# A change to a kernel

A Trainium2 kernel in raw Bass. Each change is traced through the code before it is run; then its result is given, and at the end why.

## The inputs

From the reference program:

~~~python
D_MODEL = 1024
BATCH = 1
SEQ = 256
DEPTH = 2
DEC_BATCH = 8
DEC_SEQ = 4
PAST_LEN = 1024
PAGE_SIZE = 128
HEAD_DIM = 64
H_FOX = 4
H_DIL = 4
H_DELTA = 8
W_FOX = H_FOX * HEAD_DIM
W_DIL = H_DIL * HEAD_DIM
W_DELTA = H_DELTA * HEAD_DIM
FOX_QBLK = 128
FOX_FORGET_BIAS = (2.0, 5.0, 8.0, 11.0)
DIL_PATTERNS = ((128, 1), (512, 4), (2048, 16))
DIL_WIN_MAX = 2048
DELTA_CHUNK = 64
CONV_W = 4
CONV_CH = 3 * W_DELTA
IN_SIZES = (3 * W_FOX, H_FOX, 3 * W_DIL, CONV_CH, H_DELTA, H_DELTA, W_DELTA)
IN_WIDTH = 3 * W_FOX + H_FOX + 3 * W_DIL + CONV_CH + 2 * H_DELTA + W_DELTA
PEER_HEADS = 8
PEER_NKEYS = 128
PEER_EXPERTS = PEER_NKEYS * PEER_NKEYS
PEER_QDIM = 256
PEER_HALF = PEER_QDIM // 2
PEER_TOPK = 16
PEER_TOK_BLK = 256
NORM_EPS = 1e-6
L2_EPS = 1e-6
NEG_INF = -1e30
kernel_name = 'hymba_fox_dilated_gdn_peer_step'
~~~

The reference program's inputs, by name, type and shape:

~~~text
x_prompt: float32 [1, 256, 1024]
x_sample: float32 [8, 4, 1024]
cache_fox_kv: float32 [2, 80, 128, 2, 4, 64]
cache_fox_logf: float32 [2, 80, 128, 4]
cache_dil_kv: float32 [2, 8, 1024, 2, 4, 64]
state_delta: float32 [2, 8, 8, 64, 64]
state_conv: float32 [2, 8, 3, 1536]
page_table: int32 [8, 8]
norm_mix: float32 [2, 1024]
w_in: float32 [2, 1024, 3604]
b_fox_f: float32 [2, 4]
conv_w: float32 [2, 4, 1536]
a_log: float32 [2, 8]
dt_bias: float32 [2, 8]
delta_norm: float32 [2, 64]
w_out: float32 [2, 1024, 1024]
norm_ffn: float32 [2, 1024]
peer_wq: float32 [2, 1024, 2048]
peer_keys: float32 [2, 8, 2, 128, 128]
peer_u: float32 [2, 16384, 1024]
peer_v: float32 [2, 16384, 1024]
norm_final: float32 [1024]
~~~

## The kernel

This version passes the check below. Parts that the changes do not touch are left out, as marked.

~~~python
from contextlib import ExitStack
import numpy as np
import concourse.bass as bass
from concourse import mybir
from concourse.alu_op_type import AluOpType as ALU
F32 = mybir.dt.float32
U32 = mybir.dt.uint32
I32 = mybir.dt.int32
ACT = mybir.ActivationFunctionType
AX = mybir.AxisListType
P = 128
D = 1024
DC = D // P
SEQ = 256
B = 8
T = 4
NS = B * T
N = SEQ + NS
# ... lines 19 to 25 left out
NH = 8
EPS = 1e-6
NEG = -1e30
TILES = [(0, 128), (128, 128), (256, 32)]
SLOPES = [2.0 ** (-8.0 * (h + 1) / 4) for h in range(4)]
DILK = 5
TOPK = 16
EXPERTS = 16384
UNITS = [(0, h) for h in range(NH)] + [(1, h) for h in range(NH - 1)] + [(2, 0), (2, 1), (1, NH - 1)]
NU, NV, ND = 7, 7, 8
NUNITS = len(UNITS)
ROWS = NUNITS * TOPK
ADDED = [ROWS - TOPK + k for k in range(1, TOPK, 2)]
SUMMED = [i for i in range(ROWS) if i not in ADDED]
FIRST_SLOT, LAST_SLOT = 1, (UNITS.index((2, 0)) - 3) * TOPK - 1
def sample_stages():
    names = ["gcs", "gcs_r", "rows", "dec_r", "tr_r", "kk", "kk_r", "p1", "p1_r", "p2", "p2_r", "dt", "dt_r", "wT",
             "wT_r", "sp0", "sp1"]
    names += [f"vn{h}" for h in range(NH)] + ["vn_r"] + [f"oo{h}" for h in range(NH)]
    names += [f"sc{j}" for j in range(4)] + [f"ad{h}" for h in range(NH)]
    names += ["no0", "no1", "no2", "no3", "oT", "oT_r", "lf", "lf_r", "lf2", "lf3"]
    for g in range(2):
        names += [f"q{g}"] + [f"k{g}.{p}" for p in range(4 * B + 2)] + [f"e{g}.{j}" for j in range(3)]
# ... lines 49 to 56 stand in the diff
def chunk_time(c, stage):
    return 10 * (17 + 3 * c + stage)
def norm_time(t, stage):
# ... lines 60 to 64 left out
    while any(d is not None for d in due):
# ... lines 66 to 74 left out
def shape_constants():
# ... lines 76 to 128 left out
    for part in (keep, mix | smix):
        at = 0
# ... lines 131 to 135 left out
class Banks:
    def __init__(self, filled, drained, psum):
        self.filled, self.drained, self.psum = filled, drained, psum
        self.at, self.uses, self.where, self.among = 0, [0] * 8, {}, tuple(range(8))
    def plan(self, name, i, n=1, banks=None):
        got = []
        if banks is None:
            banks = [self.among[(self.at + m) % len(self.among)] for m in range(n)]
            self.at += n
        for b in banks:
            got.append((b, self.uses[b]))
            self.uses[b] += 1
        self.where[(name, i)] = got
    def ap(self, name, i=0, k=0):
        return self.psum[:, self.where[(name, i)][k][0], :]
    def full_sem(self, name, i=0, k=0):
        return self.filled[self.where[(name, i)][k][0]]
    def out_sem(self, name, i=0, k=0):
        return self.drained[self.where[(name, i)][k][0]]
    def wait_free(self, eng, l, name, i=0, k=0):
        b, o = self.where[(name, i)][k]
        if l * self.uses[b] + o > 0:
            eng.wait_ge(self.drained[b], l * self.uses[b] + o)
    def wait_full(self, eng, l, name, i=0, k=0):
        b, o = self.where[(name, i)][k]
        eng.wait_ge(self.filled[b], l * self.uses[b] + o + 1)
    def wait_out(self, eng, l, name, i=0, k=0):
        b, o = self.where[(name, i)][k]
        eng.wait_ge(self.drained[b], l * self.uses[b] + o + 1)
# ... lines 165 to 167 left out
    def by(self, ins):
        self.given += 1
        ins.then_inc(self.sem, self.step)
        return ins
    def wait(self, eng, l, k):
        eng.wait_ge(self.sem, l * (self.n * self.step) + k * self.step)
# ... lines 174 to 176 left out
    def by(self, ins):
        self.given += 1
        ins.then_inc(self.sem, 1)
# ... lines 180 to 182 left out
def build(nc, a, where):
    ctx = ExitStack()
    with ctx:
        def sb(name, shape, dt=F32):
            return ctx.enter_context(nc.sbuf_tensor(name, shape, dt))
# ... lines 188 to 190 left out
        SIDEW = 9088
        x = sb("x", [P, 3, D])
        hT = sb("hT", [P, DC, N])
        side = sb("side", [P, SIDEW])
        ARENAW = 37376
        keep = sb("keep", [P, KEEPW])
        small = sb("small", [P, 704])
        ptab = sb("ptab", [1, B * PAGES], I32)
        pidx = sb("pidx", [B * PAGES, 2], I32)
        arena = sb("arena", [P, ARENAW])
        psum = ctx.enter_context(nc.psum_tensor("psum", [P, 8, 512], F32))
        class Area:
            def __init__(self, tensor, at, end):
                self.t, self.at, self.end = tensor, at, end
            def take(self, n):
                got = self.t[:, self.at:self.at + n]
                self.at += n
                assert self.at <= self.end, (self.at, self.end)
                return got
        def K(name):
            o, w = where[name]
            return keep[:, o:o + w]
        ident, ones, iota16, own_row, rowb = (K(n) for n in ("ident", "ones", "iota16", "own_row", "rowb"))
        sm = Area(small, 0, 704)
        ms, gain, fbias, alog, naexp = sm.take(8), sm.take(64), sm.take(12), sm.take(8), sm.take(8)
        fraw, baraw = sm.take(12), sm.take(48)
        y12, e12, s12, q12, p12, lg = (sm.take(36) for _ in range(6))
        beta, eg, qkss = sm.take(24), sm.take(48), [sm.take(16), sm.take(16)]
        mneg, den, dnorm, gm, eglS = sm.take(4), sm.take(4), sm.take(HD), sm.take(64), sm.take(64)
# ... lines 220 to 222 left out
        S_AT, A_AT, W_AT, V_AT, C_AT, M_AT, L_AT = 0, 3328, 14336, 22528, 30720, 34816, 36864
# ... lines 224 to 230 left out
        kvr = [pp.take(1024).rearrange("p (g c) -> p g c", g=2) for _ in range(2)] + [kvs]
        kvp = arena[:, V_AT + 8 * SEQ:V_AT + 8 * SEQ + 2048].rearrange("p (t g c) -> p t g c", t=2, g=2)
        zrow = [pp.take(512) for _ in range(2)] + [zs]
        tok = [pp.take(1536).rearrange("p (s c) -> p s c", s=3) for _ in range(2)] + [toks]
        mixp = arena[:, C_AT:C_AT + MIXW]
        smix = side[:, 3072:3072 + SMIXW]
        mixTp = arena[:, M_AT:M_AT + DC * SEQ].rearrange("p (c n) -> p c n", n=SEQ)
        mixTs = side[:, 8448:8704].rearrange("p (c n) -> p c n", n=NS)
        lfg = arena[:, L_AT:L_AT + 512]
        def C(name):
            o, w = where[name]
            return mixp[:, o:o + w]
        def CS(name):
            o, w = where[name]
            return smix[:, o - MIXW:o - MIXW + w]
        pj, bj = Area(arena, A_AT, V_AT), Area(side, 0, SIDEW)
# ... lines 247 to 285 left out
        at = Area(arena, 1280, W_AT)
# ... lines 287 to 294 left out
        kt_at = at.at
        KT = [at.take(2048).rearrange("p (g k) -> p g k", g=2) for _ in range(2)]
        gain_s, qTs = arena[:, kt_at:kt_at + D], arena[:, kt_at + D:kt_at + D + 16 * NS].rearrange(
            "p (c n) -> p c n", n=NS)
        OB = arena[:, C_AT - 1024:C_AT - 512]
        scs_rows = arena[:, C_AT - 512:C_AT].rearrange("p (g k) -> p g k", k=P)
        hTs = hTflat[:, 0:DC * NS].rearrange("p (c n) -> p c n", n=NS)
        QZ = hTflat[:, 256:2304].rearrange("p (g b r) -> p g b r", g=2, b=B)
        QA = side[:, 8704:8960].rearrange("p (g r) -> p g r", g=2)
# ... lines 304 to 310 stand in the diff
        scb.append(scs_rows)
        ubuf = [arena[:, W_AT + D * i:W_AT + D * i + D] for i in range(NU)]
        diag = [arena[:, W_AT + NU * D + P * i:W_AT + NU * D + P * i + P] for i in range(ND)]
        vbuf = [arena[:, V_AT + D * i:V_AT + D * i + D] for i in range(NV)]
        over_mixT = Area(arena, M_AT, M_AT + DC * SEQ)
        expert = over_mixT.take(ROWS).bitcast(U32)
        over_top, top_exp, dots, gelus, coefs = (over_mixT.take(ROWS) for _ in range(5))
        exp_sum = over_mixT.take(NUNITS)
        topv = over_mixT.take(32).rearrange("p (c k) -> p c k", c=2)
        topu = over_mixT.take(32).bitcast(U32).rearrange("p (c k) -> p c k", c=2)
        fv = over_mixT.take(16)
        posu = over_mixT.take(16).bitcast(U32)
        posw = over_mixT.take(32).bitcast(U32).rearrange("p (s k) -> p s k", s=2)
        ij = over_mixT.take(32).rearrange("p (s k) -> p s k", s=2)
        fr = Area(side, 0, SIDEW)
# ... lines 326 to 332 stand in the diff
        filled = [sem(f"bank_filled{b}") for b in range(8)]
        drained = [sem(f"bank_drained{b}") for b in range(8)]
        bk = Banks(filled, drained, psum)
# ... lines 336 to 353 left out
        dve_step = Steps(sem("dve_step"))
# ... lines 355 to 361 left out
        xn_ready = sig("xn_ready", 6)
# ... lines 363 to 396 left out
        wo_loaded = [sig(f"wo_loaded{i}", 1, 16) for i in range(2)]
        wq_loaded = [sig(f"wq_loaded{i}", 1, 16) for i in range(4)]
        keys_loaded = sig("keys_loaded", 2, 16)
        gain_loaded = sig("gain_loaded", 1, 16)
# ... lines 401 to 460 left out
        bk.among, bk.at = tuple(range(6)), 0
# ... lines 462 to 467 left out
        bk.among, bk.at = (6, 7), 0
        for u in range(8):
            bk.plan("S", (u, 0))
            bk.plan("S", (u, 1))
# ... lines 472 to 495 stand in the diff
        bk.plan("oo", 4)
        for h in range(NH):
# ... lines 498 to 554 left out
        def ring_loads(eng, l):
            for i, key in enumerate(PIECES):
                ring_free(eng, l, i)
                dst, landed = ring[i % NR], ring_loaded[i % NR]
                if key[0] == 0:
                    _, kv, b = key
# ... lines 561 to 566 left out
                elif key[0] == 1:
                    _, kv, b = key
# ... lines 569 to 573 left out
                else:
                    src = row0(l, a["w_out" if key[0] == "wo" else "peer_wq"]).rearrange(
                        "o (c p) n -> (o p) c n", p=P)[:, :, 256 * key[1]:256 * key[1] + 256]
                    eng.dma_start(dst[:, 0:DC, :], src).then_inc(landed, 16)
# ... lines 578 to 582 left out
        def _(sp):
# ... lines 584 to 594 left out
            for l in range(DEPTH):
# ... lines 596 to 627 left out
                for t in range(2):
                    bk.wait_out(sp, l, "sc", (t, LASTG))
# ... lines 630 to 643 left out
                xn_ready.wait(sp, l, 6)
                for q in range(1, 4):
                    sample_rows.by(sp.dma_start(hrow[NS * q:NS * q + NS, 2, :], hrow[0:NS, 2, :]))
                if l + 1 < DEPTH:
                    bk.wait_full(sp, l, "scs")
# ... lines 649 to 654 left out
        def _(pool):
# ... lines 656 to 660 left out
            def expert_rows(l, n, k):
                col = n * TOPK + k
                return bass.IndirectOffsetOnAxis(ap=expert[:, col:col + 1], axis=0)
# ... lines 664 to 669 stand in the diff
                pool.indirect_dma_start(ubuf[i % NU], None, a["peer_u"].rearrange("l e d -> (l e) d"),
                                        expert_rows(l, n, k)).then_inc(u_loaded[i % NU], 16)
# ... lines 672 to 678 stand in the diff
                    pool.wait_ge(v_summed, l * len(SUMMED) + SUMMED.index(i - NV) + 1)
                pool.indirect_dma_start(vbuf[i % NV], None, a["peer_v"].rearrange("l e d -> (l e) d"),
                                        expert_rows(l, n, k)).then_inc(v_loaded[i % NV], 16)
# ... lines 682 to 689 left out
            for l in range(DEPTH):
# ... lines 691 to 696 left out
                for t in range(3):
                    bk.wait_out(pool, l, "ktok", t)
                    bk.wait_out(pool, l, "fv", t)
                    bk.wait_out(pool, l, "dv", t)
                    for g, name in ((0, "fox_kv"), (1, "dil_kv")):
                        dst = row0(l, outs[name + ("_prompt" if t < 2 else "_sample")])\
                            .rearrange("o b s k h d -> (o b s) (k h d)")
                        n0, r = TILES[t] if t < 2 else (0, NS)
# ... lines 705 to 727 left out
                pool.tensor_scalar(pidx[:, 0:1], pidx[:, 0:1], float(NPOOL), None, ALU.add).then_inc(pidx_moved, 1)
# ... lines 729 to 731 left out
            for t, (n0, r) in enumerate(TILES):
                dst = outs["y_prompt"][0, n0:n0 + r, :] if t < 2 else outs["y_sample"].rearrange("b t d -> (b t) d")
                pool.wait_ge(final_ready, t + 1)
                pool.dma_start(dst, arena[0:r, D * (t + 1):D * (t + 2)]).then_inc(y_stored, 16)
            pool.wait_ge(y_stored, 48)
        @block.tensor
        def _(pe):
            pe.wait_ge(keep_loaded, 16)
            def mm(out, lhsT, rhs, start=True, stop=True):
                return pe.matmul(out, lhsT, rhs, start=start, stop=stop)
            def transposes(l, name, i, k, pieces):
# ... lines 743 to 748 left out
                last.then_inc(bk.full_sem(name, i, k), 1)
            def norm_transposes(l, name, base, rows, t):
                r = TILES[t][1]
                xn_ready.wait(pe, l, base + t + 1)
                for hf in range(2):
                    transposes(l, name, 2 * t + hf, 0,
                               [rows[0:r, (4 * hf + k) * P:(4 * hf + k + 1) * P] for k in range(4)])
            def token_rows(l, name, t, chunk, c0, w):
                n0, r = TILES[t]
# ... lines 758 to 761 left out
                last.then_inc(bk.full_sem(name, t), 1)
            def feature_rows(l, chunk, i0):
                w_wait(pe, l, chunk)
                for i in range(i0, i0 + 4):
# ... lines 766 to 770 left out
                    last.then_inc(bk.full_sem("pT", i), 1)
# ... lines 772 to 810 left out
            def each_block(l, name, i, parts):
                bk.wait_free(pe, l, name, i)
                for h in range(NH):
                    cols = slice(h * HD, (h + 1) * HD)
                    for c in range(2):
                        rows = slice(64 * c, 64 * c + 64)
                        last = mm(bk.ap(name, i)[rows, cols], *parts(rows, cols))
                last.then_inc(bk.full_sem(name, i), 1)
            def prompt_tile(l, t):
# ... lines 820 to 830 left out
                rows = (tok[t][:, 1, :], q["kb"], tok[t][:, 0, :], q["qe"])
# ... lines 832 to 867 left out
                for h in range(NH):
                    for c in range(2):
                        rows, cols = slice(64 * c, 64 * c + 64), slice(h * HD, (h + 1) * HD)
# ... lines 871 to 881 left out
            def sample_tile(l):
# ... lines 883 to 895 left out
                rows = (tok[t][:, 1, :], q["kb"], tok[t][:, 0, :], q["qe"])
# ... lines 897 to 923 left out
            def delta_chunks(l):
                for c in range(4):
                    t, hf = c // 2, c % 2
                    q = per[t]
                    rows = slice(64 * hf, 64 * hf + 64)
# ... lines 929 to 945 left out
                                last.then_inc(bk.full_sem("vn", c, p), 1)
# ... lines 947 to 972 left out
                                last.then_inc(bk.full_sem("oo", c, p), 1)
# ... lines 974 to 991 left out
                last.then_inc(bk.full_sem("vn", 4), 1)
# ... lines 993 to 1003 left out
                last.then_inc(bk.full_sem("oo", 4), 1)
# ... lines 1005 to 1040 left out
                    last.then_inc(bk.full_sem("S", (u, ah)), 1)
# ... lines 1042 to 1046 left out
            def prompt_outputs(l, u):
# ... lines 1048 to 1053 left out
                last.then_inc(bk.full_sem("O", u), 1)
# ... lines 1055 to 1074 left out
            def sample_attention(l, g):
                nk = PAGES if g == 0 else DILK
                widths = (512, 512) if g == 0 else (512, 128)
                def scores(p):
                    b, hp, k = p // 4, p // 2 % 2, p % 2
                    if p == 0:
                        q_spread.wait(pe, l, g + 1)
                    if g == 1 and p < 2:
                        bk.wait_free(pe, l, "SS", 1, k)
                    bk.wait_out(pe, l, "kTs", (g, b), 2 * hp + k)
                    w = widths[k]
                    fin = b == B - 1 and hp == 1
                    last = mm(bk.ap("SS", g, k)[:, 0:w], QZ[:, hp, b, :], KT[b % 2][:, hp, 512 * k:512 * k + w],
                              g == 1 and b == 0 and hp == 0, fin)
                    if fin:
                        last.then_inc(bk.full_sem("SS", g, k), 1)
# ... lines 1091 to 1107 left out
                last.then_inc(bk.full_sem("SN", g), 1)
# ... lines 1109 to 1129 left out
                last.then_inc(bk.full_sem("OS", g), 1)
# ... lines 1131 to 1143 left out
            def sample_queries(l):
                for p in range(8):
# ... lines 1146 to 1156 left out
                    if p % 2:
                        last.then_inc(bk.full_sem("ys", i), 1)
                yield SLOT["xT"]
                xn_ready.wait(pe, l, 6)
                transposes(l, "xTs", 0, 0, [hrow[0:NS, 2, c * P:(c + 1) * P] for c in range(DC)])
                for p in range(8):
# ... lines 1163 to 1165 left out
                    ring_wait(pe, l, ("wq", p))
# ... lines 1167 to 1172 left out
                    last.then_inc(bk.full_sem("qfs", p), 1)
                yield SLOT["scs"]
                bk.wait_free(pe, l, "scs")
# ... lines 1176 to 1180 left out
                last.then_inc(bk.full_sem("scs"), 1)
            def sample_stream(l):
                yield from sample_tile(l)
                yield from delta_sample(l)
                yield from sample_forget(l)
# ... lines 1186 to 1211 stand in the diff
                        bk.wait_free(pe, l, "qf", i)
                        for c in range(DC):
                            last = mm(bk.ap("qf", i)[:, 0:SEQ], wq[i // 4][:, c, i % 4 * P:(i % 4 + 1) * P],
                                      hT[:, c, 0:SEQ], c == 0, c == DC - 1)
                        last.then_inc(bk.full_sem("qf", i), 1)
                    for i in range(i0, i1):
# ... lines 1218 to 1229 stand in the diff
                for b in range(2):
                    pe.wait_ge(drained[b], (l + 1) * bk.uses[b])
                for s, i in enumerate(SUMMED):
                    t = UNITS[i // TOPK][0]
                    m = TILES[t][1]
# ... lines 1235 to 1247 left out
            for l in range(DEPTH):
                project(l)
                phase(pe, l, 0)
# ... lines 1251 to 1257 stand in the diff
        @block.scalar
        def _(act):
            def out_of(l, name, i, k, dst, src, func=ACT.Copy, scale=1.0):
                bk.wait_full(act, l, name, i, k)
                act.activation(dst, src, func, scale=scale).then_inc(bk.out_sem(name, i, k), 1)
            def roots(l, i, t, r, w=1):
                ms_ready.wait(act, l, i + 1)
                root_ready.by(act.activation(ms[0:r, t:t + w], ms[0:r, t:t + w], ACT.Sqrt))
            def project(l):
# ... lines 1267 to 1273 left out
                last.then_inc(bk.out_sem("csT"), 1)
                for t, (n0, r) in enumerate(TILES):
                    bk.wait_full(act, l, "fv", t)
                    act.activation(kvr[t][0:r, 0, 256:512], bk.ap("fv", t)[0:r, 0:256], ACT.Copy)
                    act.activation(fraw[0:r, 4 * t:4 * t + 4], bk.ap("fv", t)[0:r, 256:260], ACT.Copy)\
                        .then_inc(bk.out_sem("fv", t), 1)
# ... lines 1280 to 1288 left out
                for i in range(8):
# ... lines 1290 to 1292 left out
                    act.activation(qkTs[:, i, :], bk.ap("pT", i)[:, SEQ:N], ACT.Copy, scale=scale)\
                        .then_inc(bk.out_sem("pT", i), 1)
# ... lines 1295 to 1299 left out
                def conv_in(i0):
                    for i in range(i0, i0 + 4):
                        bk.wait_full(act, l, "pT", i)
                        act.activation(cT[:, i - 8, 3:3 + SEQ], bk.ap("pT", i)[:, 0:SEQ], ACT.Copy)
                        act.activation(seq[:, i - 8, :, 3:7], bk.ap("pT", i)[:, SEQ:N].rearrange(
                            "p (b s) -> p b s", b=B), ACT.Copy).then_inc(bk.out_sem("pT", i), 1)
# ... lines 1306 to 1360 left out
            def delta_chunks(l):
                for c in range(4):
                    t, rows = c // 2, slice(64 * (c % 2), 64 * (c % 2) + 64)
# ... lines 1364 to 1390 left out
            def prompt_attention(l):
                for u in range(8):
# ... lines 1393 to 1410 left out
                    last.then_inc(bk.out_sem("O", u), 1)
            def sample_attention(l, g):
                if g == 0:
# ... lines 1414 to 1419 left out
                    last.then_inc(bk.out_sem("lfT"), 1)
# ... lines 1421 to 1427 left out
                if g == 0:
                    for k in range(2):
                        bk.wait_full(act, l, "SS", 0, k)
                        act.activation(PRs[:, 512 * k:512 * k + 512], bk.ap("SS", 0, k), ACT.Exp, bias=mneg[:, 0:1],
                                       accum_out=den[:, k:k + 1]).then_inc(bk.out_sem("SS", 0, k), 1)
# ... lines 1433 to 1447 left out
                last.then_inc(bk.out_sem("OS", g), 1)
            def sample_queries(l):
# ... lines 1450 to 1456 left out
                out_of(l, "scs", 0, 0, scb[2], bk.ap("scs").rearrange("p (g k) -> p g k", g=4))
            def sample_stream(l):
                yield from sample_tile(l)
                yield from delta_sample(l)
                for g in range(2):
# ... lines 1462 to 1477 stand in the diff
                        out_of(l, "qf", i, 0, qTf[:, i % QR, :], bk.ap("qf", i)[:, 0:SEQ])
                    for t in range(2):
                        out_of(l, "sc", (t, g), 0, scb[t][:, i0:i1, :],
                               bk.ap("sc", (t, g))[:, 0:(i1 - i0) * P].rearrange("p (g k) -> p g k", k=P))
            def expert_weights(l):
# ... lines 1483 to 1490 left out
                for n, (t, h) in enumerate(UNITS):
                    cols = slice(n * TOPK, n * TOPK + TOPK)
                    act.wait_ge(dot_done, l * ROWS + (n + 1) * TOPK)
                    act.activation(gelus[:, cols], dots[:, cols], ACT.Gelu).then_inc(gelu_done, 1)
                    for k in range(TOPK):
# ... lines 1496 to 1498 left out
                        if i in SUMMED:
# ... lines 1500 to 1503 left out
                            act.activation(diag[s % ND][:, 0:m], ident if t < 2 else own_row, ACT.Copy,
                                           scale=coefs[:, i:i + 1]).then_inc(diag_ready, 1)
# ... lines 1506 to 1516 left out
            for t, (n0, r) in enumerate(TILES):
                act.wait_ge(final_ms, t + 1)
                act.activation(ms[0:r, t:t + 1], ms[0:r, t:t + 1], ACT.Sqrt).then_inc(final_root, 1)
        @block.vector
        def _(dve):
# ... lines 1522 to 1527 left out
            def tt(out, in0, in1, op):
                return v.tensor_tensor(out, in0, in1, op)
# ... lines 1530 to 1533 left out
            def stt(out, in0, scalar, in1, op0, op1):
                return v.scalar_tensor_tensor(out=out, in0=in0, scalar=scalar, in1=in1, op0=op0, op1=op1)
            def row_scale(l, i, t, r, junk):
                step(v.tensor_tensor_reduce(junk, x[0:r, t, :], x[0:r, t, :], 1.0, 0.0, ALU.mult, ALU.add,
                                            ms[0:r, t:t + 1]))
                ms_ready.by(ts(ms[0:r, t:t + 1], ms[0:r, t:t + 1], 1.0 / D, ALU.mult, EPS, ALU.add))
                root_ready.wait(dve, l, i + 1)
                step(v.reciprocal(ms[0:r, t:t + 1], ms[0:r, t:t + 1]))
            def mix_norm(l, between):
# ... lines 1543 to 1549 left out
                for t, (n0, r) in enumerate(TILES):
                    for hf in range(2):
                        bk.wait_full(dve, l, "xT_mix", 2 * t + hf)
                        tt(hT[:, 4 * hf:4 * hf + 4, n0:n0 + r],
# ... lines 1554 to 1577 stand in the diff
                gate_exp.wait(dve, l, 1)
                step(ts(s12, e12, 2.0, ALU.add))
                step(v.reciprocal(s12, s12))
# ... lines 1581 to 1588 left out
            def project(l):
                pad_zeroed.by(v.memset(cT[:, :, 0:3], 0.0))
                def gains():
                    bk.wait_full(dve, l, "vecT")
                    v.tensor_copy(gain[:, 0:56], bk.ap("vecT")[:, 0:56]).then_inc(bk.out_sem("vecT"), 1)
# ... lines 1594 to 1596 left out
                for t in range(3):
                    bk.wait_out(dve, l, "fv", t)
# ... lines 1599 to 1650 left out
            def prompt_tile(l, t):
# ... lines 1652 to 1666 left out
                for p in range(2):
# ... lines 1668 to 1670 left out
                    tt(by_pair(q["attnT"], p), pair[:, 1], by_pair(q["EXI"], p), ALU.mult)\
                        .then_inc(bk.out_sem("kk", t, p), 1)
# ... lines 1673 to 1684 left out
                tt(heads(T), own("id_own"), heads(bk.ap("p1", (t, 1))), ALU.subtract)\
                    .then_inc(bk.out_sem("p1", (t, 1)), 1)
                bk.wait_out(dve, l, "p1", (t, 1))
                level_blocks(1)
                for n, s in enumerate(LEV[t]):
# ... lines 1690 to 1696 left out
                    if s != LEV[t][-1]:
# ... lines 1698 to 1700 left out
                        tt(T, T, bk.ap("dd", (t, s)), ALU.subtract).then_inc(bk.out_sem("dd", (t, s)), 1)
# ... lines 1702 to 1704 left out
                    tt(TT, TT, bk.ap("dt", (t, s)), ALU.subtract).then_inc(bk.out_sem("dt", (t, s)), 1)
            def sample_tile(l):
# ... lines 1707 to 1709 left out
                for tp in range(2):
                    bk.wait_out(dve, l, "sc", (tp, LASTG))
# ... lines 1712 to 1762 left out
            def delta_chunks(l):
                for c in range(4):
                    t, rows = c // 2, slice(64 * (c % 2), 64 * (c % 2) + 64)
# ... lines 1766 to 1779 left out
                            .then_inc(bk.out_sem("vn", c, p), 1)
# ... lines 1781 to 1871 left out
                    last.then_inc(bk.out_sem("S", (u, ah)), 1)
# ... lines 1873 to 1893 left out
            def sample_attention(l, g):
# ... lines 1895 to 1906 left out
                for h in range(4):
                    rows, hp = slice(64 * (h % 2), 64 * (h % 2) + 64), h // 2
# ... lines 1909 to 1933 left out
                else:
                    wd = DILK * P + NS
                    tt(PRs[:, 0:512], bk.ap("SS", 1, 0), CS("sbias")[:, 0:512], ALU.add)\
                        .then_inc(bk.out_sem("SS", 1, 0), 1)
                    tt(PRs[:, 512:640], bk.ap("SS", 1, 1)[:, 0:128], CS("sbias")[:, 512:640], ALU.add)\
                        .then_inc(bk.out_sem("SS", 1, 1), 1)
                    tt(PRs[:, 640:672], bk.ap("SN", 1)[:, 0:NS], CS("sbias")[:, 640:672], ALU.add)\
                        .then_inc(bk.out_sem("SN", 1), 1)
# ... lines 1942 to 1952 left out
                for h in range(4):
                    rows, hp = slice(64 * (h % 2), 64 * (h % 2) + 64), h // 2
# ... lines 1955 to 1957 left out
                last.then_inc(bk.out_sem("OT", g), 1)
            def sample_queries(l):
                for i in range(4):
                    yield SLOT[f"y{2 * i + 2}"]
                    part = x[0:NS, 2, 256 * i:256 * i + 256]
                    bk.wait_full(dve, l, "ys", i)
                    tt(part, part, bk.ap("ys", i)[0:NS, 0:256], ALU.add).then_inc(bk.out_sem("ys", i), 1)
# ... lines 1965 to 1977 left out
                v.tensor_copy(hTs, bk.ap("xTs")[:, 0:DC * NS].rearrange("p (c n) -> p c n", c=DC))\
                    .then_inc(bk.out_sem("xTs"), 1)
# ... lines 1980 to 1985 left out
            def diag_of(rows, hp, h):
                at = QZ[rows, hp, 0, 4 * h:4 * h + 4]
                return bass.AP(tensor=at.tensor, offset=at.offset, ap=[[DC * N, HD], [P + 16, B], [1, 4]])
            def pick(l, n):
                t, h = UNITS[n]
                scores = unit_scores(n)
                cols = slice(n * TOPK, n * TOPK + TOPK)
                if t < 2:
                    bk.wait_out(dve, l, "sc", (t, GROUP_OF[h]))
                else:
                    bk.wait_out(dve, l, "scs")
# ... lines 1997 to 2046 left out
                tt(expert[:, cols], ij[:, 0, :], ij[:, 1, :], ALU.add).then_inc(expert_ready, 1)
                yield
            def expert_dots(l):
                first_of_1 = TOPK * (NH + 1)
                def dot(n, k):
# ... lines 2052 to 2056 left out
                    v.tensor_tensor_reduce(ubuf[i % NU], ubuf[i % NU], hrow[:, t, :], 1.0, 0.0, ALU.mult,
                                                       ALU.add, dots[:, i:i + 1]).then_inc(dot_done, 1)
# ... lines 2059 to 2065 left out
                def residual_part(t, done=dve_step):
                    r = TILES[t][1]
                    own = [s for s, i in enumerate(SUMMED) if UNITS[i // TOPK][0] == t]
                    dve.wait_ge(v_summed, l * len(SUMMED) + own[-1] + 1)
# ... lines 2070 to 2077 stand in the diff
                    if n == 0:
                        ahead = (stage for m in (1, 2) for stage in pick(l, m))
                    elif n + 2 < NUNITS:
                        ahead = pick(l, n + 2)
# ... lines 2082 to 2095 left out
                for n, i in enumerate(ADDED):
# ... lines 2097 to 2099 left out
                    stt(x[:, 1, :], vbuf[i % NV], coefs[:, i:i + 1], x[:, 1, :], ALU.mult, ALU.add)\
                        .then_inc(v_added, 1)
                dve.wait_ge(v_added, (l + 1) * len(ADDED))
# ... lines 2103 to 2109 stand in the diff
            dve.wait_ge(init_done, 1)
            dve.wait_ge(x_loaded, 48)
            dve.wait_ge(keep_loaded, 16)
# ... lines 2113 to 2121 left out
            for t, (n0, r) in enumerate(TILES):
                row = arena[0:r, D * (t + 1):D * (t + 2)]
                v.tensor_tensor_reduce(row, x[0:r, t, :], x[0:r, t, :], 1.0, 0.0, ALU.mult, ALU.add,
                                       ms[0:r, t:t + 1]).then_inc(final_step, 1)
                dve.wait_ge(final_step, 3 * t + 1)
                ts(ms[0:r, t:t + 1], ms[0:r, t:t + 1], 1.0 / D, ALU.mult, EPS, ALU.add).then_inc(final_ms, 1)
                dve.wait_ge(final_root, t + 1)
                v.reciprocal(ms[0:r, t:t + 1], ms[0:r, t:t + 1]).then_inc(final_step, 1)
                dve.wait_ge(final_step, 3 * t + 2)
                ts(row, x[0:r, t, :], ms[0:r, t:t + 1], ALU.mult).then_inc(final_step, 1)
                dve.wait_ge(final_step, 3 * t + 3)
                tt(row, row, arena[0:r, 0:D], ALU.mult).then_inc(final_ready, 1)
# ... lines 2134 to 2160 left out
~~~

## The check

Each version is built for the chip and then run in the instruction-level simulator with its race detector on. The run must end, and the outputs must be finite and agree with the reference within bounds. A version can fail by a data race, a semaphore race, a deadlock, NaN or inf, wrong values, a read of memory that it has not written, or a refusal by the build. The simulator fills memory that was never written with NaN and refuses most reads of bytes that still belong to an earlier tile. The race detector takes semaphore waits and drains, with what follows from them, as order. Queue order serves between TensorE's matmuls and transposes, except in the row-tile case below; on another engine it does not order a compute instruction's write after an earlier compute instruction's read, whatever the distance. It also counts as data races, when nothing orders them, two engines on one PSUM bank and 32-partition quadrant, reads included; two matmuls from different row tiles of one tiling mode into one bank and quadrant; and two Pool instructions in which different Q7 cores both read or both write the same 16 partitions, the cores being counted from each operand's start partition. A wait on an engine's compute instruction covers its earlier compute instructions. Most reads of SBUF or PSUM bytes last written under another tensor's name are refused, padding included.

## Change 1, to the kernel above

~~~diff
--- before.py
+++ after.py
@@ -49,8 +49,18 @@
         names += [f"pt{g}", f"pt{g}_r"] + [f"v{g}.{p}" for p in range(2 * B)] + [f"b{g}.{j}" for j in range(3)]
     names += [f"y{p}" for p in range(9)] + ["r0", "r1", "r2", "xT", "xT_r"] + [f"f{p}" for p in range(9)]
     names += ["scs", "scs_r"]
-    span = LAST_SLOT - FIRST_SLOT
-    return {name: FIRST_SLOT + i * span // (len(names) - 1) for i, name in enumerate(names)}
+    rows = {"dec_r": 12, "lf2": 18, "lf3": 16, "pt0": 8, "pt1": 6, "xT": 4, "scs": 12}
+    rows |= {f"{s}{h}": 5 for s in ("vn", "oo") for h in range(NH)}
+    rows |= {f"sc{j}": 4 for j in range(4)} | {f"ad{j}": 4 for j in range(2, 6)}
+    rows |= {f"k0.{p}": 8 for p in range(4 * B)} | {f"k1.{p}": 2 if p % 2 else 8 for p in range(4 * B)}
+    rows |= {f"v0.{p}": 8 for p in range(2 * B)} | {f"v1.{p}": 4 if p % 2 else 8 for p in range(2 * B)}
+    rows |= {f"y{p}": 8 for p in range(8)} | {f"f{p}": 14 for p in range(8)}
+    at, slots = 0, {}
+    for name in names:
+        slots[name] = at
+        at += rows.get(name, 3)
+    span, end = LAST_SLOT - FIRST_SLOT, slots[names[-1]]
+    return {name: FIRST_SLOT + s * span // end for name, s in slots.items()}
 SLOT = sample_stages()
 def tile_time(t, stage):
     return 10 * stage + t
@@ -304,7 +314,7 @@
         PTn, lfrn = side[:, 4864:4992], side[:, 4992:5120]
         wo = arena[:, W_AT:W_AT + DC * D].rearrange("p (c n) -> p c n", n=D)
         wq = [arena[:, o:o + 4096].rearrange("p (c n) -> p c n", n=512)
-              for o in (W_AT - 8192, W_AT - 4096, V_AT, V_AT + 4096)]
+              for o in (V_AT, V_AT + 4096, W_AT - 8192, W_AT - 4096)]
         QR = 8
         qTf = arena[:, A_AT:A_AT + QR * SEQ].rearrange("p (c n) -> p c n", n=SEQ)
         scb = [arena[:, C_AT + 2048 * i:C_AT + 2048 * i + 2048].rearrange("p (g k) -> p g k", k=P) for i in range(2)]
@@ -326,7 +336,7 @@
         hrow = fr.take(3 * D).rearrange("p (t c) -> p t c", t=3)
         keysr = fr.take(2048).rearrange("p (g d) -> p g d", g=16)
         keysT = fr.take(2048).rearrange("p (g k) -> p g k", g=16)
-        gain_row = side[:, fr.at:fr.at + D]
+        gain_row = hrow[:, 2, :]
         spare = fr.take(256).rearrange("p (c k) -> p c k", c=2)
         cand, cand2 = fr.take(256), fr.take(256)
         oneh = fr.take(512).rearrange("p (s k a) -> p s k a", s=2, a=16)
@@ -472,24 +482,31 @@
             bk.plan("PT", u)
             bk.plan("O", u)
         bk.among, bk.at = tuple(range(8)), 0
-        for t in range(2):
-            bk.plan("y", 2 * t)
-            bk.plan("y", 2 * t + 1)
-            if t == 1:
-                bk.plan("xT_ffn", 0)
-                bk.plan("xT_ffn", 1)
+        bk.plan("y", 0)
+        bk.plan("y", 1)
         for i in range(4):
             bk.plan("kyT", i)
-        for i in range(2, 4):
-            bk.plan("xT_ffn", i)
+        bk.plan("y", 2)
+        bk.plan("xT_ffn", 0)
+        bk.plan("xT_ffn", 1)
+        for i in range(2):
+            bk.plan("qfirst", (0, i))
+        bk.plan("sc", (0, 0))
+        bk.plan("y", 3)
+        bk.plan("xT_ffn", 2)
+        bk.plan("xT_ffn", 3)
+        for i in range(2):
+            bk.plan("qfirst", (1, i))
+        bk.plan("sc", (1, 0))
         QGROUPS = [(0, 2), (2, 4), (4, 8), (8, 12), (12, 16)]
         GROUP_OF = [g for g, (i0, i1) in enumerate(QGROUPS) for _ in range(i0 // 2, i1 // 2)]
         LASTG = len(QGROUPS) - 1
         for g, (i0, i1) in enumerate(QGROUPS):
-            for i in range(i0, i1):
-                bk.plan("qf", i)
-            for t in range(2):
-                bk.plan("sc", (t, g))
+            if g:
+                for i in range(i0, i1):
+                    bk.plan("qf", i)
+                for t in range(2):
+                    bk.plan("sc", (t, g))
         bk.among, bk.at = (2, 3, 4, 5, 6, 7), 0
         plan_tile(2)
         bk.plan("vn", 4)
@@ -664,6 +681,8 @@
             def gather_u(l, n, k):
                 i = n * TOPK + k
                 if k == 0:
+                    if n == 0:
+                        bk.wait_full(pool, l, "y", 3)
                     pool.wait_ge(expert_ready, l * NUNITS + n + 1)
                 if i >= NU:
                     pool.wait_ge(dot_done, l * ROWS + i - NU + 1)
@@ -672,7 +691,7 @@
             def gather_v(l, n, k):
                 i = n * TOPK + k
                 if i == 0:
-                    bk.wait_full(pool, l, "sc", (1, LASTG))
+                    bk.wait_full(pool, l, "sc", (1, GROUP_OF[3]))
                 if i - NV in ADDED:
                     pool.wait_ge(v_added, l * len(ADDED) + ADDED.index(i - NV) + 1)
                 elif i >= NV:
@@ -1186,26 +1205,50 @@
                 for g in range(2):
                     yield from sample_attention(l, g)
                 yield from sample_queries(l)
-            def out_projection(l):
-                for t, (n0, r) in enumerate(TILES[0:2]):
-                    for hf in range(2):
-                        if t == 0:
-                            wo_loaded[hf].wait(pe, l, 1)
-                        bk.wait_free(pe, l, "y", 2 * t + hf)
-                        for c in range(DC):
-                            last = mm(bk.ap("y", 2 * t + hf)[0:r, :], mixTp[:, c, n0:n0 + r],
-                                      wo[:, c, 512 * hf:512 * hf + 512], c == 0, c == DC - 1)
-                        last.then_inc(bk.full_sem("y", 2 * t + hf), 1)
-                    if t == 1:
-                        norm_transposes(l, "xT_ffn", 3, hrow[:, 0, :], 0)
+            def out_half(l, t, hf):
+                if t == 0:
+                    wo_loaded[hf].wait(pe, l, 1)
+                bk.wait_free(pe, l, "y", 2 * t + hf)
+                for c in range(DC):
+                    last = mm(bk.ap("y", 2 * t + hf), mixTp[:, c, P * t:P * t + P],
+                              wo[:, c, 512 * hf:512 * hf + 512], c == 0, c == DC - 1)
+                last.then_inc(bk.full_sem("y", 2 * t + hf), 1)
+            def scores(l, t, g):
+                i0, i1 = QGROUPS[g]
+                bk.wait_free(pe, l, "sc", (t, g))
+                for i in range(i0, i1):
+                    last = mm(bk.ap("sc", (t, g))[:, (i - i0) * P:(i - i0 + 1) * P], qTf[:, i % QR, P * t:P * t + P],
+                              keysT[:, i, :])
+                last.then_inc(bk.full_sem("sc", (t, g)), 1)
+            def first_queries(l, t):
+                norm_transposes(l, "xT_ffn", 3, hrow[:, t, :], t)
+                bk.wait_out(pe, l, "xT_ffn", 2 * t)
+                bk.wait_out(pe, l, "xT_ffn", 2 * t + 1)
+                for i in range(2):
+                    if t == 0 and i == 0:
+                        wq_loaded[0].wait(pe, l, 1)
+                    bk.wait_free(pe, l, "qfirst", (t, i))
+                    for c in range(DC):
+                        last = mm(bk.ap("qfirst", (t, i))[:, 0:P], wq[0][:, c, i * P:(i + 1) * P],
+                                  hT[:, c, P * t:P * t + P], c == 0, c == DC - 1)
+                    last.then_inc(bk.full_sem("qfirst", (t, i)), 1)
+                bk.wait_out(pe, l, "kyT", 0)
+                for i in range(2):
+                    bk.wait_out(pe, l, "qfirst", (t, i))
+                scores(l, t, 0)
+            def retrieval(l):
+                out_half(l, 0, 0)
+                out_half(l, 0, 1)
                 keys_loaded.wait(pe, l, 2)
                 for i in range(4):
                     transposes(l, "kyT", i, 0, [keysr[:, 4 * i + k, :] for k in range(4)])
-                norm_transposes(l, "xT_ffn", 3, hrow[:, 1, :], 1)
-            def retrieval(l):
-                for i in range(4):
-                    bk.wait_out(pe, l, "xT_ffn", i)
+                out_half(l, 1, 0)
+                first_queries(l, 0)
+                out_half(l, 1, 1)
+                first_queries(l, 1)
                 for g, (i0, i1) in enumerate(QGROUPS):
+                    if g == 0:
+                        continue
                     for i in range(i0, i1):
                         if i % 4 == 0:
                             wq_loaded[i // 4].wait(pe, l, 1)
@@ -1218,12 +1261,8 @@
                         if i % 4 == 0:
                             bk.wait_out(pe, l, "kyT", i // 4)
                         bk.wait_out(pe, l, "qf", i)
-                    for t, (n0, r) in enumerate(TILES[0:2]):
-                        bk.wait_free(pe, l, "sc", (t, g))
-                        for i in range(i0, i1):
-                            last = mm(bk.ap("sc", (t, g))[0:r, (i - i0) * P:(i - i0 + 1) * P], qTf[:, i % QR, n0:n0 + r],
-                                      keysT[:, i, :])
-                        last.then_inc(bk.full_sem("sc", (t, g)), 1)
+                    for t in range(2):
+                        scores(l, t, g)
             def expert_sums(l):
                 sample = Woven(sample_stream(l))
                 sample.upto(0)
@@ -1251,7 +1290,6 @@
                 mixc_loaded.wait(pe, l, 1)
                 mixers(l)
                 phase(pe, l, 1)
-                out_projection(l)
                 retrieval(l)
                 expert_sums(l)
                 phase(pe, l, 2)
@@ -1462,16 +1500,20 @@
                     yield from sample_attention(l, g)
                 yield from sample_queries(l)
             def retrieval(l):
-                for t, (n0, r) in enumerate(TILES[0:2]):
-                    roots(l, 7 + t, t, r)
-                    if t == 1:
-                        for i in range(4):
-                            out_of(l, "kyT", i, 0, keysT[:, 4 * i:4 * i + 4, :],
-                                   bk.ap("kyT", i)[:, :].rearrange("p (g k) -> p g k", g=4))
-                for t, (n0, r) in enumerate(TILES[0:2]):
-                    out_of(l, "xT_ffn", 2 * t + 1, 0, hT[:, 4:8, n0:n0 + r],
-                           bk.ap("xT_ffn", 2 * t + 1)[:, 0:4 * r].rearrange("p (c n) -> p c n", c=4))
+                for i in range(4):
+                    out_of(l, "kyT", i, 0, keysT[:, 4 * i:4 * i + 4, :],
+                           bk.ap("kyT", i)[:, :].rearrange("p (g k) -> p g k", g=4))
+                for t in range(2):
+                    roots(l, 7 + t, t, P)
+                    out_of(l, "xT_ffn", 2 * t + 1, 0, hT[:, 4:8, P * t:P * t + P],
+                           bk.ap("xT_ffn", 2 * t + 1).rearrange("p (c n) -> p c n", c=4))
+                    for i in range(2):
+                        out_of(l, "qfirst", (t, i), 0, qTf[:, i, P * t:P * t + P], bk.ap("qfirst", (t, i))[:, 0:P])
+                    out_of(l, "sc", (t, 0), 0, scb[t][:, 0:2, :],
+                           bk.ap("sc", (t, 0))[:, 0:2 * P].rearrange("p (g k) -> p g k", k=P))
                 for g, (i0, i1) in enumerate(QGROUPS):
+                    if g == 0:
+                        continue
                     for i in range(i0, i1):
                         if i >= QR and (i == i0 or i % QR == 0):
                             bk.wait_full(act, l, "sc", (1, GROUP_OF[(i1 - 1 - QR) // 2]))
@@ -1554,24 +1596,18 @@
                            bk.ap("xT_mix", 2 * t + hf)[:, 0:4 * r].rearrange("p (c n) -> p c n", c=4),
                            gain[:, 48 + 4 * hf:52 + 4 * hf][:, :, None].to_broadcast([P, 4, r]), ALU.mult)\
                             .then_inc(bk.out_sem("xT_mix", 2 * t + hf), 1)
-            def ffn_norm(l):
-                gain_loaded.wait(dve, l, 1)
-                for t, (n0, r) in enumerate(TILES[0:2]):
-                    for hf in range(2):
-                        part = x[0:r, t, 512 * hf:512 * hf + 512]
-                        bk.wait_full(dve, l, "y", 2 * t + hf)
-                        tt(part, part, bk.ap("y", 2 * t + hf)[0:r, :], ALU.add)\
-                            .then_inc(bk.out_sem("y", 2 * t + hf), 1)
-                    bk.wait_out(dve, l, "y", 2 * t)
-                    bk.wait_out(dve, l, "y", 2 * t + 1)
-                    row_scale(l, 7 + t, t, r, hrow[0:r, t, :])
-                    xn_ready.by(stt(hrow[0:r, t, :], x[0:r, t, :], ms[0:r, t:t + 1], gain_row[0:r, :], ALU.mult,
-                                    ALU.mult))
-                for t, (n0, r) in enumerate(TILES[0:2]):
-                    bk.wait_full(dve, l, "xT_ffn", 2 * t)
-                    v.tensor_copy(hT[:, 0:4, n0:n0 + r],
-                                  bk.ap("xT_ffn", 2 * t)[:, 0:4 * r].rearrange("p (c n) -> p c n", c=4))\
-                        .then_inc(bk.out_sem("xT_ffn", 2 * t), 1)
+            def ffn_norm(l, t):
+                for hf in range(2):
+                    part = x[:, t, 512 * hf:512 * hf + 512]
+                    bk.wait_full(dve, l, "y", 2 * t + hf)
+                    tt(part, part, bk.ap("y", 2 * t + hf), ALU.add).then_inc(bk.out_sem("y", 2 * t + hf), 1)
+                bk.wait_out(dve, l, "y", 2 * t)
+                bk.wait_out(dve, l, "y", 2 * t + 1)
+                row_scale(l, 7 + t, t, P, hrow[:, t, :])
+                xn_ready.by(stt(hrow[:, t, :], x[:, t, :], ms[:, t:t + 1], gain_row, ALU.mult, ALU.mult))
+                bk.wait_full(dve, l, "xT_ffn", 2 * t)
+                v.tensor_copy(hT[:, 0:4, P * t:P * t + P], bk.ap("xT_ffn", 2 * t).rearrange("p (c n) -> p c n", c=4))\
+                    .then_inc(bk.out_sem("xT_ffn", 2 * t), 1)
             def log1p_exp(l, y, out):
                 step(stt(e12, y, -1.0, y, ALU.mult, ALU.min))
                 gate_arg.by(ts(q12, y, 1.0, ALU.mult))
@@ -2070,8 +2106,6 @@
                     for hf in range(2):
                         part = x[0:r, t, 512 * hf:512 * hf + 512]
                         (done if hf else dve_step).by(tt(part, part, psum[0:r, YB[t][hf], :], ALU.add))
-                for _ in pick(l, 0):
-                    pass
                 sample = Woven(sample_stream(l))
                 ahead = iter(())
                 for n in range(NUNITS):
@@ -2103,7 +2137,11 @@
                 residual_part(1)
                 settle()
             def retrieval(l):
-                ffn_norm(l)
+                gain_loaded.wait(dve, l, 1)
+                ffn_norm(l, 0)
+                for _ in pick(l, 0):
+                    pass
+                ffn_norm(l, 1)
                 expert_dots(l)
             dve_zero = v.memset(small[:, :], 0.0)
             dve_zero.then_inc(init_done, 1)
~~~

### Trace

1. The hunks in order.
- `sample_stages`: weighted slot numbers; same names, same order.
- `wq`: entries 0 and 1 move to V_AT, entries 2 and 3 to W_AT-8192.
- `gain_row`: moves from the tail of `fr` to `hrow[:, 2, :]`.
- Bank plan: new order, new name `qfirst`, and group 0 scores per tile.
- `gather_u`: adds a wait on `y` 3. `gather_v`: waits on `sc` (1, GROUP_OF[3]).
- PE: `out_half`, `scores` and `first_queries` are interleaved.
- ACT `retrieval`: same interleaving, writing `keysT`, `hT`, `qTf`, `scb`.
- DVE: `ffn_norm(l, t)` per tile; `pick(l, 0)` moves between the two calls and leaves `expert_dots`.

2. Slots. The step is an integer map of a non-decreasing count, from FIRST_SLOT 1 to LAST_SLOT (15-3)*16-1 = 191. It starts at 1 and ends at 191, and order is kept. Several names share a slot, since the smallest weights scale to less than one. Slots pace the weaving on each engine; the banks' semaphores printed around it still carry the data order. Nothing fails here on the printed lines.

3. `wq` placement. V_AT = 22528, so entries 0 and 1 are 22528..30720; entries 2 and 3 are 6144..14336. `qTf` is 3328..5376, clear of them. `vbuf` is 22528..29696, over entries 0 and 1. GROUP_OF is [0,1,2,2,3,3,4,4], so GROUP_OF[3] = 2, the group (4, 8). `sc` (1, 2) full follows the `qf` matmuls for i < 8, which read entries 0 and 1. Later queries read entries 2 and 3. The shortened gather wait is enough. The SP loads' own waits are left out.

4. `ubuf` is 14336..21504, over `wo` at 14336..22528. Because expert_ready for unit 0 now comes early, can the gather overwrite `wo` while `out_half(l, 1, 1)` reads it? `bk.wait_full(pool, l, "y", 3)` closes that: the last `wo` matmul increments it. `diag`, 21504..22528, is written after dot_done, which itself follows the gathers.

5. `gain_row`. `spare`, `cand` and so on start at side 7168, where the old `gain_row` stood. `pick(l, 0)` now writes them before `ffn_norm(l, 1)` reads the gain, so the move to side 2048..3072 removes that clash. The sample rows written into `hrow[.., 2, :]` come in the woven stream, which runs after both `ffn_norm` calls on DVE. The load of the gain and its waits are left out.

6. Banks. The rotation gives y0=0, y1=1, kyT=2..5, y2=6, xT_ffn 0,1 = 7,0, qfirst (0,*) = 1,2, sc(0,0)=3, y3=4, xT_ffn 2,3 = 5,6, qfirst (1,*) = 7,0, sc(1,0)=1. PE issues in this order, and each use is guarded by `wait_free`: `out_half`, `first_queries` and `scores` have it printed; inside `transposes` it is left out. Could PE, ACT and DVE form a cycle? DVE `pick(l, 0)` needs ACT's `sc` (0, 0) copy, which needs PE's `first_queries(l, 0)`, which needs `ffn_norm(l, 0)`, already issued. ACT's second `roots` needs DVE's `ffn_norm(l, 1)`, which needs y3 from PE, which needs only the drain of kyT 2 in bank 4. No cycle.

7. `hT`, `qTf`. PE waits both xT_ffn drains before `qfirst`, and both qfirst drains before `scores`. ACT rewriting `qTf` slots at i = 8 waits for `sc` (1, GROUP_OF[(12-1-8)//2]) = `sc` (1, 1), after both group 0 scores in PE order. That is safe. `scores` also waits kyT 0 for `keysT`.

8. Now the early `pick(l, 0)`. Its results live in `over_mixT = Area(arena, M_AT, M_AT + DC * SEQ)`, exactly the bytes of `mixTp`. Formerly all `y` matmuls had been consumed before any pick. Now `out_half(l, 1, 1)` is issued on PE after `first_queries(l, 0)` and reads `mixTp[:, c, 128:256]`. Do pick's writes fall in those columns?

Offsets from M_AT, with NUNITS = 8+7+3 = 18 and ROWS = 288: `expert` 0..288, `over_top` 288..576, `top_exp` 576..864, `dots` 864..1152, `gelus` 1152..1440, `coefs` 1440..1728, `exp_sum` 1728..1746, `topv` 1746..1778, `topu` 1778..1810, `fv` 1810..1826, `posu` 1826..1842, `posw` 1842..1874, `ij` 1874..1906.

The tile 1 columns are 256c+128..256c+256. Unit 0's slices of `expert` (0..16), `over_top` (288..304, column 32 of c=1) and `top_exp` (576..592, column 64 of c=2) are tile 0 columns, already read for y0 and y1. `fv` to `ij` lie at columns 18..114 of c=7, also tile 0. But for c = 6, tile 1 is 1664..1792: `topv` 1746..1778 lies wholly inside, and `topu` 1778..1792 does too.

9. Does anything order those writes after the read? The printed head of `pick` waits only `bk.wait_out(dve, l, "sc", (0, 0))`. That covers PE work up to `sc` (0, 0): out_half (0,0), (0,1) and (1,0), but not (1,1), which comes later in PE's stream. The DVE waits on `y` 3 in `ffn_norm(l, 1)`, after the pick. The new `y` 3 wait sits on Pool only and guards `ubuf`. Lines 1997 to 2046 of pick, unchanged, are left out; there the per-half top values and indices must be produced before `ij` and `expert`, and `topv`/`topu` are the shared (not per-unit) buffers for them. In the kernel above no wait for `y` was needed there.

10. So DVE writes `topv` while PE reads mixTp c=6 for y3, on the same partitions. It is a write after read across engines with no semaphore between, since the Trainium skill says the engines synchronize only through semaphores. If the write lands first, the y3 sums would also be wrong, but the detector meets the unordered pair first.

11. Ranking: the unordered `topv`/`topu` write against the `out_half(l, 1, 1)` read of `mixTp` does not depend on a rare schedule. The remaining places close on printed lines or hang on omitted load waits. The forecast is a data race in SBUF; the doubt is the unprinted body of `pick`.

Verdict before the run: it fails with a data race (chance of passing: 10 in 100).

### Result

The version failed with a data race.

~~~text
RaceCondition: Single-core race (core 0)
WRITE(arena) without proper synchronization with prior op READ(arena) which is PE instruction #1253, but this WRITE is only synchronized with PE instructions through #1246.
Prior Instruction I-10750 :  PE Matmult out=[dt.float32@psum_set+2048:[[4096, 128], [1, 512]]] in=[dt.float32@arena_set+20992:[[37376, 128], [1, 512]], dt.float32@arena_set+36480:[[37376, 128], [1, 128]]] start_tensor_calc=False stop_tensor_calc=False tile_size=(128, 128) tile_position=(0, 0) 
Current Instruction I-20186 : DVE Max wait:S[bank_drained3]>=22 out=[dt.float32@arena_set+36562:[[37376, 128], [1, 8]]] in=[dt.float32@arena_set+30720:[[37376, 128], [1, 128]]]  update:S[dve_step]++1
~~~

## Trying a fix

Steps 8 to 10 found this. The DVE Max at 36562 is `topv`, 34816+1746; PE #1253, reading 36480, is c=6 of `out_half(l, 1, 1)`, while `bank_drained3` covers only #1246, the end of `scores(l, 0, 0)`. DVE must await `y` 3 before `pick(l, 0)`.

~~~diff
--- before.py
+++ after.py
@@ -2140,4 +2140,5 @@
                 gain_loaded.wait(dve, l, 1)
                 ffn_norm(l, 0)
+                bk.wait_full(dve, l, "y", 3)
                 for _ in pick(l, 0):
                     pass
~~~

The last matmul of `out_half(l, 1, 1)` fills `y` 3, so the wait covers every read of `mixTp` before any pick write, `topu` and later buffers included. PE reaches that matmul with no result of the pick: it needs `ffn_norm(l, 0)`, already issued, and ACT's drain of `kyT` 2. So no cycle arises. The doubt left is a second fault in the moved `wq` and `gain_row` loads, whose waits are left out. Chance of passing: 80 in 100.

The patched version passed the check.

The run ended without a race or deadlock, so the added wait cures the fault; the patched version was not run on a chip. "DVE must await" goes too far: keeping the early writes off those bytes would also do. "covers only #1246" means through #1246. Given up is the overlap of `pick(l, 0)` with `out_half(l, 1, 1)`; the early pick stays. Pool's `y` 3 wait now repeats what `expert_ready` implies. No hunk was tested alone.

## Why change 1 failed

The deciding rule is the Trainium skill's: engines run in parallel and synchronize only through semaphores. Before the change, `ffn_norm` waited on all four `y` banks before any pick, so every read of `mixTp` came first; `pick` itself needed no wait for them. The change put `pick(l, 0)` ahead of DVE's wait on `y` 3, so a chip can overwrite bytes of `mixTp` before the y3 matmuls have read them (not run).

The trace in hindsight. Steps 8 and 9 decided it: the offsets inside the tile 1 columns, and a pick wait that stops at `sc` (0, 0). One false reason stands in step 6: y3 "needs only the drain of kyT 2 in bank 4". In PE's stream it also stands behind `first_queries(l, 0)`, which waits for `xn_ready`, `wq_loaded[0]` and the `xT_ffn`, `kyT` 0 and `qfirst` drains; its finding of no cycle still follows, since DVE's `ffn_norm(l, 0)` precedes the pick. The same order lets the patched version wait for `y` 3 there without a deadlock. Step 9 inferred the `topv` write from left-out lines, and the message settled it. The gain load's waits in step 5 remain unprinted; the patched version passed with them as they are.

To carry over. When work is moved ahead of a wait that put it after another engine's instructions, compare by offset the bytes it writes, scratch buffers included, with those that these instructions read or write, and the bytes it reads with those that they write. Where they meet, check how far its remaining waits reach in that engine's stream.
